# A change to a kernel

A Trainium2 kernel in raw Bass for eight cores. Each change is traced through the code before it is run; then its result is given, and at the end why.

## The inputs

From the reference program:

~~~python
D_MODEL = 2048
BATCH = 16
SEQ = 256
DEPTH = 1
DEC_BATCH = 4
DEC_SEQ = 2048
PAST_LEN = 512
GRID_W = 64
N_HEADS_A = 16
HEAD_DIM_A = 64
WIDTH_A = N_HEADS_A * HEAD_DIM_A
NA_ROWS = 8
NA_COLS = 16
N_GROUPS_B = 8
GROUP_DIM_B = 128
WIDTH_B = N_GROUPS_B * GROUP_DIM_B
CHUNK = 128
MIX_WIDTH = WIDTH_A + WIDTH_B
IN_WIDTH = 3 * WIDTH_A + 2 * WIDTH_B
D_FF = 5632
N_MOD = 9
EPS = 1e-6
Q_BLOCK = 128
NEG_INF = -1e30
def setup_inputs(seed: int = 0) -> dict:
    key = jax.random.key(seed)
    ks = jax.random.split(key, 26)
    f32 = jnp.float32
    D, L = D_MODEL, DEPTH
    def nrm(k, shape, s):
        return jax.random.normal(k, shape, f32) * s
    def gain(k, shape):
        return 1.0 + 0.01 * jax.random.normal(k, shape, f32)
    return {
        "x_prompt": nrm(ks[0], (BATCH, SEQ, D), 1.0),
        "x_sample": nrm(ks[1], (DEC_BATCH, DEC_SEQ, D), 1.0),
        "cache_k": nrm(ks[2], (DEC_BATCH, L, PAST_LEN, N_HEADS_A, HEAD_DIM_A), 1.0),
        "cache_v": nrm(ks[3], (DEC_BATCH, L, PAST_LEN, N_HEADS_A, HEAD_DIM_A), 1.0),
        "c": nrm(ks[4], (DEC_BATCH, D), 1.0),
        "c_ctx": nrm(ks[5], (D,), 1.0),
        "w_ada": nrm(ks[6], (L, D, N_MOD * D), 0.1 * D ** -0.5),
        "b_ada": nrm(ks[7], (L, N_MOD * D), 0.01),
        "ffn1_norm": gain(ks[8], (L, D)),
        "ffn1_w_gate": nrm(ks[9], (L, D, D_FF), D ** -0.5),
        "ffn1_w_up": nrm(ks[10], (L, D, D_FF), D ** -0.5),
        "ffn1_w_down": nrm(ks[11], (L, D_FF, D), D_FF ** -0.5),
        "mix_norm": gain(ks[12], (L, D)),
        "w_in": nrm(ks[13], (L, D, IN_WIDTH), D ** -0.5),
        "rpb": nrm(ks[14], (L, N_HEADS_A, 2 * NA_ROWS - 1, 2 * NA_COLS - 1), 0.1),
        "gmlp_norm": gain(ks[15], (L, WIDTH_B)),
        "w_s": nrm(ks[16], (L, N_GROUPS_B, CHUNK, CHUNK), CHUNK ** -0.5),
        "b_s": gain(ks[17], (L, N_GROUPS_B, CHUNK)),
        "out_norm_a": gain(ks[18], (L, WIDTH_A)),
        "out_norm_b": gain(ks[19], (L, WIDTH_B)),
        "w_out": nrm(ks[20], (L, MIX_WIDTH, D), MIX_WIDTH ** -0.5),
        "ffn2_norm": gain(ks[21], (L, D)),
        "ffn2_w_gate": nrm(ks[22], (L, D, D_FF), D ** -0.5),
        "ffn2_w_up": nrm(ks[23], (L, D, D_FF), D ** -0.5),
        "ffn2_w_down": nrm(ks[24], (L, D_FF, D), D_FF ** -0.5),
        "final_norm": gain(ks[25], (D,)),
    }
~~~

## The kernel

This version passes the check below. Parts that the changes do not touch are left out, as marked.

~~~python
import contextlib
import numpy as np
import concourse.bass as bass
import concourse.mybir as mybir
from concourse.bass_utils import run_bass_kernel_spmd
F32 = mybir.dt.float32
BF16 = mybir.dt.bfloat16
AF = mybir.ActivationFunctionType
ALU = mybir.AluOpType
AX = mybir.AxisListType
D = 2048
DFF = 5632
NFG = 22
# ... lines 14 to 37 left out
    def up(self, key):
        self.value += self.step
        self.at[key] = self.value
        return self.sem, self.step
# ... lines 42 to 57 left out
    def wait_ge(self, sig, key):
        value = 1 if self.first else sig.at[key]
        if self.first or self.met.get(sig, 0) < value:
            self.met[sig] = value
            self.h.wait_ge(sig.sem, value)
class Group:
    pass
def weave(main, *sides):
    state = [[gen, start, start, every, 0] for gen, start, every in sides]
    m = 0
    for _ in main:
        for s in state:
            while s[0] is not None and s[1] <= m:
                if next(s[0], "end") == "end":
                    s[0] = None
                s[4] += 1
                s[1] = s[2] + s[4] * s[3]
        m += 1
    for s in state:
        if s[0] is not None:
            for _ in s[0]:
                pass
# ... lines 80 to 82 left out
def ffn_order(nunits, lead):
    done = 0
# ... lines 85 to 133 left out
def mixin_plan(g):
# ... lines 135 to 140 left out
    def add(kind, **kw):
# ... lines 142 to 173 left out
        ev.bank = g.turn_bank % 8
# ... lines 175 to 179 left out
        elif kind in ("u", "vg"):
            free[ev.bank] = [("mx_ev_act", (ev.i, "cp"))]
        elif kind == "gs":
            free[ev.bank] = [("n_rstd", ("ms", 1, g.tiles_own.index(ev.tile)))]
# ... lines 184 to 253 left out
class Builder:
# ... lines 255 to 296 left out
    def f32(self, kb, n):
        off = int(kb * 256)
        assert off * 4 == kb * 1024 and off + n <= WORDS, (kb, n)
        return self.arena[:, off:off + n]
# ... lines 301 to 304 left out
    def bank(self, b, n=512):
        return self.ps[:, b * 512:b * 512 + n]
# ... lines 307 to 312 left out
    def site(self, name, sq, rstd, ntmp, Dn):
        z = Group()
# ... lines 315 to 320 stand in the diff
        self.ident = f32(0, 128)
        self.onesb = b16(0.5, 128)
        self.modT = f32(0.75, 288).rearrange("p (s m) -> p s m", s=2)
        self.coef = f32(1.875, 160).rearrange("p (s k c) -> p s k c", s=2, k=5)
        self.gains_t = f32(2.5, 64).rearrange("p (k c) -> p k c", k=4)
# ... lines 326 to 331 stand in the diff
        self.sq4 = [b16(H0 + 32 + 4 * k, 2048).rearrange("p (r t) -> p r t", r=4) for k in range(2)]
        self.xSH = f32(X0, 16 * 1280).rearrange("p (c t) -> p c t", c=16)
# ... lines 334 to 347 left out
        self.psq = b16(T0 + 8, 512).rearrange("p (c t) -> p c t", c=4)
        self.n2 = self.site("n2", [b16(T0 + k, 512) for k in range(4)],
# ... lines 350 to 355 stand in the diff
        g = self.GS = Group()
        g.name, g.isS, g.nsub_all, g.nts = "S", True, 10, 8
        g.tiles_all, g.tiles_own = self.sh, self.sh[:2]
        g.hsub = lambda dc, ts: hS[ts // 4][:, dc, (ts % 4) * 128:(ts % 4 + 1) * 128]
        g.n = self.n2
# ... lines 361 to 382 left out
        self.p1 = self.site("p1", None, [self.rstdP], [f32(72, 512), f32(82, 512)], D)
        self.p1.sets = (0, 0)
# ... lines 385 to 389 left out
        self.F1P.fin, self.F1P.fin_banks, self.F1P.sites = self.p2, (6,), ("p1",)
# ... lines 391 to 432 left out
        self.s2 = [self.tile("s%d" % k, 1, 512, lambda dc, k=k: self.xS2[:, dc, 512 * k:512 * k + 512],
                             lambda dc, k=k: h2[k][:, dc, :], 512 * k) for k in range(2)]
# ... lines 435 to 440 stand in the diff
        self.tp2 = self.tile("p", 0, 512, lambda dc: xP2[dc // 8][:, dc % 8, :], lambda dc: hP2[:, dc, :])
# ... lines 442 to 447 stand in the diff
        self.rstd4 = [f32(T0 + 10 + 0.125 * k, 4) for k in range(3)]
        self.fgain = f32(4, 2048)
        self.ostage = [f32(kb, 2048) for kb in [12, 20, 28] * 3 + [G0, G0 + 8, G0 + 16]]
    def ffn(self, name, which, tiles, gkb, akb, weights, gk, mode, lead):
        F = Group()
        F.name, F.which, F.tiles, F.weights, F.gk, F.mode, F.lead = name, which, tiles, weights, gk, mode, lead
        F.units = [(fg, t) for fg in range(NFG) for t in range(len(tiles))]
        F.wg = [self.b16(gkb + 4 * k, 2048).rearrange("p (c f) -> p c f", c=16) for k in range(3)]
        F.wu = [self.b16(gkb + 12 + 4 * k, 2048).rearrange("p (c f) -> p c f", c=16) for k in range(3)]
        F.wd = [self.b16(WD0 + 8 * k, 4096).rearrange("p (fc d) -> p fc d", fc=2) for k in range(2)]
        F.sg = self.f32(akb, 512)
        F.actb = [self.b16(akb + 2 + 2 * k, 1024).rearrange("p (fc t) -> p fc t", fc=2) for k in range(3)]
        F.fin = None
# ... lines 461 to 464 left out
            self.arena = es.enter_context(nc.sbuf_tensor("arena", [128, WORDS], F32))
# ... lines 466 to 486 left out
    def sp_program(self, e):
        S = self.S
# ... lines 489 to 499 left out
        for k in range(2):
            e.wait_ge(S("n_tmp"), ("n2", "s%d" % k, 15))
            e.h.dma_start(out=self.xscr[:, :, 512 * k:512 * k + 512], in_=self.xSH[:, :, 512 * k:512 * k + 512]).then_inc(
                *S("xs_out%d" % k, True).up("all"))
        e.wait_ge(S("n_tmp"), ("n2", "s2", 15))
# ... lines 505 to 509 left out
        e.wait_ge(S("n_h"), ("n2", "s2", 15))
# ... lines 511 to 517 left out
        e.wait_ge(S("mx_mm"), ("S", g.plan[-1].i))
        for k in range(4):
            e.h.dma_start(out=self.xP1[:, 4 * k:4 * k + 4, :], in_=self.xpscr[:, 4 * k:4 * k + 4, :]).then_inc(*S("xp_in%d" % k, True).up("p1"))
# ... lines 521 to 532 left out
        for ev in g.stores:
            e.wait_ge(S("mx_ev_" + ev.st), ("P", ev.i, "st"))
# ... lines 535 to 540 left out
        e.wait_ge(S("gm_out"), ("P", 3, 1, 0))
        e.wait_ge(S("mx_mm"), ("P", g.plan[-1].i))
# ... lines 543 to 548 left out
        e.wait_ge(S("fu_mm"), ("f2", len(self.F2.units) - 3, 1))
# ... lines 550 to 560 left out
    def sp_ph(self, e, k):
        S = self.S
        if k < 2:
            e.wait_ge(S("gv_vn"), ("S", 3))
        else:
            e.wait_ge(S("n_tmp"), ("p1", "p", 2 * k - 3))
        e.h.dma_start(out=self.phst[k % 2], in_=self.xpscr[:, 2 * k:2 * k + 2, :]).then_inc(*S("ph_in%d" % (k % 2), True).up(k))
    def sp_xs(self, e, k):
        S = self.S
        e.h.dma_start(out=self.xS2[:, 2 * k:2 * k + 2, :], in_=self.xscr[:, 2 * k:2 * k + 2, :]).then_inc(*S("xs_in%d" % k, True).up("all"))
    def sp_eb(self, e, k):
        S = self.S
# ... lines 573 to 576 left out
    def sp_prompt_in(self, e):
        S = self.S
        e.wait_ge(S("n_h"), ("n1", "s2", 15))
        for k in range(9):
# ... lines 581 to 585 left out
            if k:
                ts, half = divmod(k - 1, 2)
                e.wait_ge(S("pp_ev_act"), k - 1)
                e.wait_ge(S("pp_ev_dve"), k - 1)
                e.h.dma_start(out=self.xpscr[:, half * 8:half * 8 + 8, ts * 128:(ts + 1) * 128], in_=self.pout).then_inc(*S("pp_out", True).up(k - 1))
        e.wait_ge(S("pp_out", True), 7)
    def pool_program(self, e):
        S = self.S
        F = self.F1S
# ... lines 595 to 610 left out
        for si in range(5, 20):
            self.pool_slab(e, g, si)
            if si == 5:
                e.wait_ge(S("xs_out0", True), "all")
                e.wait_ge(S("xs_out1", True), "all")
                e.wait_ge(S("n_tmp"), ("n2", "s2", 15))
                e.h.dma_start(out=g.wsT, in_=self.w_sT_s.rearrange("p (g i) -> p g i", g=8)).then_inc(*S("ws_S", True).up("all"))
        vlast = [ev.i for ev in g.plan if ev.kind == "v"][-1]
        F = self.F1P
        done = self.slab_done(g)
        e.wait_ge(S("mx_mm"), ("S", vlast))
        e.h.dma_start(out=self.cvb, in_=self.cv.rearrange("(s p) c -> p s c", p=128)).then_inc(*S("cv_in", True).up("all"))
        for which, k, slab in ((0, 0, 15), (0, 1, 15), (0, 2, 16), (1, 0, 16), (1, 1, 17), (1, 2, 17)):
            self.pool_gu(e, F, which, k, ("S", done[slab]))
        self.pool_wd(e, F, 0, ("S", done[18]))
        self.pool_wd(e, F, 1, ("S", done[19]))
        weave(self.pool_ffn(e, F, self.GP), (self.pool_prefetch(e), 312, 14))
        g = self.GP
        e.wait_ge(S("sa_pv"), NS - 1)
        e.h.dma_start(out=g.wsT, in_=self.w_sT.rearrange("p (g i) -> p g i", g=8)).then_inc(*S("ws_P", True).up("all"))
        for si in range(5, 20):
# ... lines 632 to 656 stand in the diff
    def pool_out(self, e, t):
        S = self.S
        e.wait_ge(S("fg_in", True), "all")
        for st in range(4):
            o = self.ostage[4 * t + st]
            for q in range(4):
                if YSIDE[16 * t + 4 * st + q] == "act":
# ... lines 664 to 669 stand in the diff
        done = {ev.si: ev.i for ev in g.plan if ev.last_of_slab and ev.si is not None}
        if g.isS:
            kb = [ev.i for ev in g.plan if ev.kind == "kb"][-1]
            done.update({si: kb for si in range(4)})
        else:
            done.update({0: 0, 1: 0})
        return done
    def pool_slab(self, e, g, si):
        S = self.S
        if si >= 5:
            e.wait_ge(S("mx_mm"), (g.name, self.slab_done(g)[si - 5]))
# ... lines 681 to 684 left out
    def pool_wo(self, e, j):
        S = self.S
        slot = self.wo_slot(j)
        e.h.dma_start(out=self.wo[slot], in_=self.w_out[j % 8].rearrange("p (c f) -> p c f", c=16)).then_inc(
            *S("sl_in%d" % slot, True).up(("o", j)))
    def pool_prefetch(self, e):
        S = self.S
# ... lines 692 to 697 left out
        S = self.S
# ... lines 699 to 712 left out
        S = self.S
# ... lines 714 to 720 left out
    def pool_gu(self, e, F, up, hc, after):
        S = self.S
        if after is not None:
            e.wait_ge(S("mx_mm"), after)
        dst = (F.wu if up else F.wg)[hc % 3]
        e.h.dma_start(out=dst, in_=F.weights[up][hc].rearrange("p (c f) -> p c f", c=16)).then_inc(
            *S("%s_w%s%d" % (F.name, "gu"[up], hc % 3), True).up(hc))
    def pool_wd(self, e, F, fg, after):
        S = self.S
        if after is not None:
            e.wait_ge(S("mx_mm"), after)
        e.h.dma_start(out=F.wd[fg % 2], in_=F.weights[2][fg].rearrange("p (fc d) -> p fc d", fc=2)).then_inc(
            *S("%s_wd%d" % (F.name, fg % 2), True).up(fg))
    def pool_ffn(self, e, F, nxt):
        S, f = self.S, F.name
        nt = len(F.tiles)
        for what, u, i in ffn_order(len(F.units), F.lead):
            if what == "mark":
# ... lines 739 to 744 stand in the diff
                e.wait_ge(S("fd_mm"), (f, u, 15))
                if fg + 2 < NFG:
                    self.pool_wd(e, F, fg + 2, None)
                elif nxt is not None:
                    self.pool_slab(e, nxt, fg + 2 - NFG + 3)
            elif what == "gu" and i % 16 == 15:
                for fc, up in ([(0, 0), (0, 1), (1, 0), (1, 1)] if u == 0 else [(i // 32, i // 16 % 2)]):
                    if u == 0 and i < 63:
                        continue
                    hc = 2 * fg + fc
                    if hc + 3 < 2 * NFG:
                        e.wait_ge(S("fu_mm" if up else "fg_mm"), (f, u, fc))
                        self.pool_gu(e, F, up, hc + 3, None)
    def pe_program(self, e):
        S = self.S
# ... lines 760 to 774 left out
        e.wait_ge(S("fd_acc"), ("f1s", len(self.F1S.units) - 1, 15))
        for t in range(3):
            e.wait_ge(S("n_rstd"), ("n2", "s%d" % t))
# ... lines 778 to 780 left out
        weave(self.pe_ffn(e, self.F1P), (self.pe_attn_s(e), 0, 1.75))
        e.wait_ge(S("fd_acc"), ("f1p", len(self.F1P.units) - 1, 15))
        e.wait_ge(S("n_rstd"), ("p2", "p"))
        e.wait_ge(S("n_rstd"), ("ms", 0, 0))
        e.wait_ge(S("n_rstd"), ("ms", 0, 1))
        self.pe_mixin(e, self.GP)
        self.pe_mixin_end(e, self.GP)
        weave(self.pe_mixout(e, "S", self.s2, self.ms, 0, self.s3, (2, 3)), (self.pe_attn_p(e), 0, 2.5))
        run(self.pe_mixout(e, "P", [self.tp2], self.mp, 8, self.p3, (5,)))
        e.wait_ge(S("mo_acc"), ("P", 15, 0))
# ... lines 791 to 797 stand in the diff
            for k in range(a, b):
                self.pe_ada(e, k)
            yield
    def pe_x_in(self, e, ts):
        S = self.S
        e.wait_ge(S("x_in%d" % (ts % 3), True), ts)
        for q in range(4):
            k = 4 * ts + q
            if XPREV[k] is not None:
# ... lines 807 to 811 left out
    def pe_norm1(self, e, t, groups):
        S = self.S
        e.wait_ge(S("c_ones"), "all")
        n = self.sh[t].n
        if t:
            e.wait_ge(S("n_rstd"), ("n1", "s%d" % (t - 1)))
        for gr in groups:
            e.wait_ge(S("n_sq"), ("n1", t, gr))
# ... lines 820 to 822 left out
            mm.then_inc(*S("n_sum").up(("n1", t, gr)))
    def pe_ada(self, e, a):
        S = self.S
# ... lines 826 to 828 left out
        if a in (8, 16, 24, 28, 32, 48):
            e.wait_ge(S("mod_ev"), (16 + {8: 0, 16: 4, 24: 8, 28: 12, 32: 14, 48: 16}[a], 1))
        j = ADA[a]
        for dc in range(16):
# ... lines 833 to 843 left out
    def pe_prompt_in(self, e):
        S = self.S
        for k in range(9):
# ... lines 847 to 851 left out
            if k:
                e.wait_ge(S("pp_ev_act"), k - 1)
                e.wait_ge(S("pp_ev_dve"), k - 1)
# ... lines 855 to 864 left out
    def pe_prompt_sum(self, e, k, part):
        S = self.S
        ts, half = divmod(k, 2)
        if k == 0 and part == 0:
            e.wait_ge(S("n_rstd"), ("n1", "s2"))
# ... lines 870 to 874 left out
    def pe_stat(self, e, z, t, dc, n, bank, first, stop):
        S = self.S
        k = z.at_pe
        z.at_pe += 1
# ... lines 879 to 884 stand in the diff
        z.at_pe += 1
        e.wait_ge(S("n_sq"), (z.name, t, dc))
        for st in range(4):
            mm = e.h.matmul(self.bank(4 + t % 2)[:, 4 * t + st:4 * t + st + 1], lhsT=z.sq[k % 4][:, st * 128:(st + 1) * 128],
                            rhs=self.onesb[:, 0:1], start=dc == 0 and st == 0, stop=dc == 15 and st == 3, skip_group_check=True)
        mm.then_inc(*S("n_sum").up((z.name, t, dc)))
    def pe_ffn(self, e, F):
        S, f = self.S, F.name
        units = F.units
        downs, late = [], []
        for what, u, i in ffn_order(len(units), F.lead):
# ... lines 896 to 898 left out
            fg, t = units[u]
            T = F.tiles[t]
            n = T.n
            if what == "gu":
# ... lines 903 to 924 left out
                continue
            k = len(downs)
            if i == 0:
                e.wait_ge(S("%s_wd%d" % (f, fg % 2), True), fg)
# ... lines 929 to 931 left out
            for fc in range(2):
                mm = e.h.matmul(self.bank(2 + k % 2, n), lhsT=F.wd[fg % 2][:, fc, i * 128:(i + 1) * 128],
                                rhs=F.actb[u % len(F.actb)][:, fc, 0:n], start=fc == 0, stop=fc == 1)
# ... lines 935 to 940 stand in the diff
        for t, i in late:
            self.pe_ffn_stat(e, F, t, i)
    def pe_ffn_stat(self, e, F, t, dc):
        S = self.S
        T = F.tiles[t]
        if F is self.F2:
# ... lines 947 to 959 stand in the diff
            if ev.kind == "kb":
                T = ev.tile
                for dc in range(16):
                    e.wait_ge(S("n_h"), (g.n.name, T.name, dc))
                    for b in range(8):
                        si = b // 2
                        if dc == 0:
                            e.wait_ge(S("sl_in%d" % si, True), (nm, si))
                            for name, key in ev.prevs[b] or []:
                                e.wait_ge(S(name), (nm,) + key)
                        mm = e.h.matmul(self.bank(b, T.n), lhsT=g.slots[si][:, dc, (b % 2) * 128:(b % 2 + 1) * 128], rhs=T.h(dc),
                                        start=dc == 0, stop=dc == 15)
                mm.then_inc(*S("mx_mm").up((nm, ev.i)))
# ... lines 973 to 975 left out
            if ev.kind == "kc":
# ... lines 977 to 982 left out
                mm.then_inc(*S("mx_mm").up((nm, ev.i)))
                continue
            for name, key in ev.prev or []:
                e.wait_ge(S(name), key if name in ("gm_add", "n_rstd") else (nm,) + key)
            if ev.kind == "gs":
                t = g.tiles_own.index(ev.tile)
                for k in range(8):
                    e.wait_ge(S("n_sq"), ("ms", 1, t, k))
                    mm = e.h.matmul(self.bank(ev.bank), lhsT=self.onesb, rhs=self.gsq[k], start=k == 0, stop=k == 7)
                mm.then_inc(*S("n_sum").up(("ms", 1, t)))
                continue
            if ev.kind == "kx":
# ... lines 995 to 998 left out
                mm.then_inc(*S("mx_mm").up((nm, ev.i)))
                continue
            if ev.kind == "ck":
# ... lines 1002 to 1005 left out
                mm.then_inc(*S("mx_mm").up((nm, ev.i)))
# ... lines 1007 to 1025 left out
            mm.then_inc(*S("mx_mm").up((nm, ev.i)))
    def pe_mixin_end(self, e, g):
        S, nm = self.S, g.name
# ... lines 1029 to 1031 left out
        S, g = self.S, self.GS
# ... lines 1033 to 1062 left out
    def pe_half_norm(self, e, z, banks):
        S = self.S
        prior = None
        for gi in range(len(z.groups) + 1):
            for k in range(8):
                if prior is not None:
                    pg, pk = prior
                    sq = z.at_pe
                    z.at_pe += 1
                    e.wait_ge(S("n_sq"), (z.name,) + z.groups[pg] + (pk,))
                    e.h.matmul(self.bank(banks[pg]), lhsT=self.onesb, rhs=z.sq[sq % 4], start=pk == 0, stop=pk == 7).then_inc(
# ... lines 1074 to 1077 left out
        S, g = self.S, self.GP
# ... lines 1079 to 1104 left out
            yield
        yield from self.pe_half_norm(e, self.mp, (4, 5))
# ... lines 1107 to 1113 stand in the diff
            j = j0 + d // 2
            e.wait_ge(S("sl_in%d" % self.wo_slot(j), True), ("o", j))
            for t, T in enumerate(tiles):
                if cnt >= 2:
                    e.wait_ge(S("mo_acc"), keys[cnt - 2])
                for mc in range(16):
# ... lines 1120 to 1124 left out
                    if mc == 15:
                        mm.then_inc(*S("mo_mm").up((nm, d, t)))
                        keys.append((nm, d, t))
# ... lines 1128 to 1140 stand in the diff
        e.wait_ge(S("fd_acc"), ("f2", len(self.F2.units) - 3 + t, 15))
        for st in range(4):
            for q in range(4):
                k = 16 * t + 4 * st + q
                if YPREV[k] is not None:
                    pt, pr = divmod(YPREV[k], 16)
                    e.wait_ge(S("y_ev_" + YSIDE[YPREV[k]]), (pt,) + divmod(pr, 4))
                if YBANKS[k] == 4:
                    e.wait_ge(S("n_rstd"), ("fin", 2))
                for r in range(4):
                    mm = e.h.transpose(self.bank(YBANKS[k])[:, r * 128:(r + 1) * 128], T.x(4 * q + r)[:, st * 128:(st + 1) * 128], self.ident)
                mm.then_inc(*S("y_mm").up((t, st, q)))
                yield
    def act_program(self, e):
        S = self.S
# ... lines 1156 to 1158 left out
        s0, s1, s2 = self.sh
# ... lines 1160 to 1173 left out
        for a, b in MOD1:
            run(self.act_apply(e, self.n1, self.sh, range(a, b)))
        weave(self.act_ffn(e, self.F1S), (self.act_prompt_in(e), 160, 30))
        self.act_mixin(e, self.GS)
# ... lines 1178 to 1184 stand in the diff
        run(self.act_out(e, 2))
    def act_x_in(self, e, a, b):
        S = self.S
# ... lines 1188 to 1192 left out
    def act_norm1(self, e, t, ts, groups):
        S = self.S
# ... lines 1195 to 1197 left out
        for gr in groups:
            if gr >= 2:
                e.wait_ge(S("n_sum"), ("n1", t, gr - 2))
            elif t:
                e.wait_ge(S("n_sum"), ("n1", t - 1, gr + 2))
            e.h.activation(self.sq4[gr % 2][:, :, 0:n], self.xSH[:, 4 * gr:4 * gr + 4, 512 * t:512 * t + n], AF.Square).then_inc(
                *S("n_sq").up(("n1", t, gr)))
    def act_rstd1(self, e, t):
        n = self.sh[t].n
        e.wait_ge(self.S("n_sum"), ("n1", t, 3))
        self.act_rstd(e, self.n1.rstd[t][:, 0:n], self.bank(7, n), D, ("n1", "s%d" % t))
    def act_rstd(self, e, out, sums, Dn, key):
        S = self.S
        e.h.activation(out, sums, AF.Ln, scale=1.0 / Dn, bias=self.eps_t).then_inc(*S("n_ln").up(key))
        e.wait_ge(S("n_ln"), key)
        e.h.activation(out, out, AF.Exp, scale=-0.5).then_inc(*S("n_rstd").up(key))
    def act_apply(self, e, z, tiles, chunks=range(16)):
        S = self.S
        for T in tiles:
            if z is self.p1:
                e.wait_ge(S("gm_out"), ("S", 3, 1, 1))
            for dc in chunks:
                e.wait_ge(S("n_tmp"), (z.name, T.name, dc))
                e.h.activation(T.h(dc), z.ntmp[dc % 2][:, 0:T.n], AF.Identity, bias=self.mod(T.s, z.sets[1])[:, dc:dc + 1]).then_inc(
                    *S("n_h").up((z.name, T.name, dc)))
# ... lines 1223 to 1233 stand in the diff
            e.wait_ge(S("pp_tr"), k)
            if k:
                e.wait_ge(S("pp_out", True), k - 1)
            e.h.copy(self.pout[:, 0:4, :], self.bank(5).rearrange("p (r t) -> p r t", r=4)).then_inc(*S("pp_ev_act").up(k))
            yield
            for part in range(2):
                if part:
                    e.wait_ge(S("pp_sum"), (k, 0))
                elif k:
                    e.wait_ge(S("pp_sum"), (k - 1, 1))
                e.wait_ge(S("pp_ev_dve" if part else "pp_ev_act"), k)
                e.h.activation(self.psq, self.pout[:, 4 * part:4 * part + 4, :], AF.Square).then_inc(*S("pp_sq").up((k, part)))
# ... lines 1246 to 1248 left out
    def act_ffn(self, e, F):
        S, f = self.S, F.name
        units = F.units
        prior = None
        for what, u, i in ffn_order(len(units), F.lead):
            if what == "mark":
                yield
                continue
            fg, t = units[u]
            T = F.tiles[t]
            if what == "gu":
                if (u == 0 and i == 63) or (u > 0 and i % 32 == 15):
                    for fc in (range(2) if u == 0 else [i // 32]):
                        e.wait_ge(S("fg_mm"), (f, u, fc))
                        if prior is not None:
                            e.wait_ge(S("f_act"), prior)
                        e.h.activation(F.sg[:, 0:T.n], self.bank(2 * fc if u == 0 else 0, T.n), AF.Silu if F.mode == "silu" else AF.Tanh,
                                       scale=1.0 if F.mode == "silu" else 0.5).then_inc(*S("f_silu").up((f, u, fc)))
# ... lines 1267 to 1273 stand in the diff
                    e.wait_ge(S("sa_mix"), NS - 1)
                if F is self.F1S and t == 0 and i == 0:
                    e.wait_ge(S("pp_out", True), 7)
                self.act_square(e, F.fin, (F.fin.name, T.name if F is not self.F2 else t, i), T.x(i), T.n)
        if F.fin is not None:
            self.act_ffn_rstd(e, F, len(F.tiles) - 1)
    def act_ffn_rstd(self, e, F, t):
        S = self.S
        T, z = F.tiles[t], F.fin
        if F is self.F2:
            e.wait_ge(S("n_sum"), ("fin", t, 15))
            self.act_rstd(e, self.rstd4[t], self.bank(4 + t % 2)[:, 4 * t:4 * t + 4], D, ("fin", t))
            return
        e.wait_ge(S("n_sum"), (z.name, T.name, 15))
# ... lines 1288 to 1297 left out
    def act_mixin(self, e, g):
        S, nm = self.S, g.name
        tiles = list(g.tiles_all)
# ... lines 1301 to 1303 left out
        for ev in g.plan:
            if ev.kind == "kc":
                e.wait_ge(S("mx_mm"), (nm, ev.i))
# ... lines 1307 to 1310 left out
            if ev.kind == "kb":
                e.wait_ge(S("mx_mm"), (nm, ev.i))
# ... lines 1313 to 1320 left out
            if ev.kind == "u":
                e.wait_ge(S("mx_mm"), (nm, ev.i))
                e.h.activation(g.gu[:, 2 * (ev.si - 4) + ev.cc, ev.tile.tok:ev.tile.tok + ev.tile.n], self.bank(ev.bank, ev.tile.n),
                               AF.Gelu_apprx_tanh).then_inc(*S("mx_ev_act").up((nm, ev.i, "cp")))
            elif ev.kind == "vg":
                s, ts = ev.si - 8, ev.ts
                n = s * g.nts + ts
                e.wait_ge(S("mx_mm"), (nm, ev.i))
# ... lines 1329 to 1334 left out
                e.h.activation(g.gsq[n % 2], g.gv[s % 2][:, ts, :], AF.Square).then_inc(*S("gv_sq").up((nm, s, ts)))
# ... lines 1336 to 1340 left out
            elif ev.kind == "gsq":
                t = g.tiles_own.index(ev.tile)
                if t:
                    e.wait_ge(S("n_sum"), ("ms", 1, t - 1))
                for k in range(8):
                    e.wait_ge(S("gm_out"), (nm, k // 2, k % 2, t))
                    e.h.activation(self.gsq[k], g.gu[:, k, t * 512:t * 512 + 512], AF.Square).then_inc(*S("n_sq").up(("ms", 1, t, k)))
            elif ev.kind == "gs":
                t = g.tiles_own.index(ev.tile)
                e.wait_ge(S("n_sum"), ("ms", 1, t))
# ... lines 1351 to 1354 left out
            elif ev.kind in ("q", "v", "ck", "kx") and ev.side == "act":
                e.wait_ge(S("mx_mm"), (nm, ev.i))
                dst, src = self.mix_dst(g, ev)
                e.h.copy(dst, src).then_inc(*S("mx_ev_act").up((nm, ev.i, "cp")))
# ... lines 1359 to 1365 left out
            if ev.st == "act":
                e.wait_ge(S("mx_mm"), (nm, ev.i))
# ... lines 1368 to 1372 left out
        S = self.S
# ... lines 1374 to 1385 left out
        S = self.S
# ... lines 1387 to 1410 left out
    def act_half_norm(self, e, z):
        for gi in range(len(z.groups) + 1):
            for k in range(8):
                if gi and k == 2:
                    key = (z.name,) + z.groups[gi - 1]
                    e.wait_ge(self.S("n_sum"), key + (7,))
# ... lines 1417 to 1422 left out
        S = self.S
# ... lines 1424 to 1443 left out
    def act_mixout(self, e, nm, tiles, z):
        S = self.S
        for d in range(16):
            for t, T in enumerate(tiles):
                for _ in range(3):
                    yield
                e.wait_ge(S("mo_acc"), (nm, d, t))
                self.act_square(e, z, (z.name, T.name, d), T.x(d), T.n)
                yield
        for t, T in enumerate(tiles):
            e.wait_ge(S("n_sum"), (z.name, T.name, 15))
            self.act_rstd(e, z.rstd[t], self.bank((2 + t) if nm == "S" else 5, T.n), D, (z.name, T.name))
    def act_out(self, e, t):
        S = self.S
# ... lines 1458 to 1466 left out
    def out_place(self, e, t, st):
        S = self.S
        k = 4 * t + st
        e.wait_ge(S("n_rstd"), ("fin", t))
        e.wait_ge(S("fu_mm"), ("f2", len(self.F2.units) - 2, 1))
        if 3 <= k < 9:
            e.wait_ge(S("y_out%d" % (k % 3), True), k - 3)
        if k >= 9:
            e.wait_ge(S("fu_mm"), ("f2", len(self.F2.units) - 1, 1))
    def dve_program(self, e):
        S = self.S
        e.h.memset(self.eps_t, EPS).then_inc(*S("c_eps").up("all"))
        e.h.memset(self.onesb, 1.0).then_inc(*S("c_ones").up("all"))
        s0, s1, s2 = self.sh
# ... lines 1481 to 1484 left out
        run(self.dve_apply(e, self.n1, self.sh, range(*MOD1[0])))
        for k in range(1, 5):
            self.dve_mod1(e, k)
            run(self.dve_apply(e, self.n1, self.sh, range(*MOD1[k])))
        weave(self.dve_ffn(e, self.F1S), (self.dve_ada_side(e), 24, 7),
              (self.dve_ada_rest(e), 150, 8.25), (self.dve_prompt_in(e), 160, 30))
        self.dve_mixin(e, self.GS)
# ... lines 1492 to 1498 stand in the diff
        run(self.dve_out(e, 2))
    def dve_x_in(self, e, a, b):
        S = self.S
# ... lines 1502 to 1506 left out
    def dve_mod1(self, e, k):
        S = self.S
# ... lines 1509 to 1511 left out
        for s in range(2):
            e.wait_ge(S("mod_ev"), (16 + a, s))
            e.h.scalar_tensor_tensor(self.coef[:, s, 0, a:b], self.mod(s, 1)[:, a:b], 1.0, self.gains_t[:, 0, a:b], ALU.add, ALU.mult).then_inc(
                *S("coef").up(("n1", k, s)))
        e.wait_ge(S("coef"), ("n1", k, 1))
    def dve_ada(self, e, j0, j1, after):
        S = self.S
        e.wait_ge(S("ada_mm"), after)
        psv = self.bank(4)[:, 0:288].rearrange("p (j s) -> p j s", s=2)
        for s in range(2):
            e.h.tensor_tensor(self.modT[:, s, j0:j1], psv[:, j0:j1, s], self.bada_t[:, j0:j1], ALU.add).then_inc(*S("mod_ev").up((j0, s)))
    def dve_ada_side(self, e):
        S = self.S
# ... lines 1525 to 1527 left out
        for s in range(2):
            e.wait_ge(S("mod_ev"), (32, s))
# ... lines 1530 to 1532 left out
    def dve_ada_rest(self, e):
        S = self.S
# ... lines 1535 to 1537 left out
        for s in range(2):
            e.wait_ge(S("mod_ev"), (48, s))
            for kk, mi, gi in ((2, 4, 1), (3, 7, 2)):
# ... lines 1541 to 1546 stand in the diff
        for T in tiles:
            ti = int(T.name[1:] or 0) if T.name != "p" else 0
            e.wait_ge(S("n_rstd"), (z.name, T.name))
            for dc in chunks:
                if z is self.p1 and dc % 2 == 0:
                    e.wait_ge(S("ph_in%d" % (dc // 2 % 2), True), dc // 2)
                if z.count >= 2:
                    e.wait_ge(S("n_h"), z.tmps[z.count - 2])
                z.tmps.append((z.name, T.name, dc))
                z.count += 1
                e.h.scalar_tensor_tensor(z.ntmp[dc % 2][:, 0:T.n], T.x(dc), self.coef[:, T.s, z.sets[0], dc:dc + 1], z.rstd[ti][:, 0:T.n],
                                         ALU.mult, ALU.mult).then_inc(*S("n_tmp").up((z.name, T.name, dc)))
                yield
    def dve_prompt_in(self, e):
        S = self.S
        for k in range(8):
# ... lines 1563 to 1566 left out
            e.h.tensor_copy(self.pout[:, 4:8, :], self.bank(6).rearrange("p (r t) -> p r t", r=4)).then_inc(*S("pp_ev_dve").up(k))
# ... lines 1568 to 1570 left out
    def dve_ffn(self, e, F):
        S, f = self.S, F.name
# ... lines 1573 to 1575 left out
        for what, u, i in ffn_order(len(units), F.lead):
# ... lines 1577 to 1579 left out
            fg, t = units[u]
# ... lines 1581 to 1606 left out
            elif F is self.F1P:
                e.wait_ge(S("xp_in%d" % (i // 4), True), "p1")
            e.h.scalar_tensor_tensor(T.x(i), self.bank(2 + nd % 2, n), self.coef[:, T.s, F.gk, i:i + 1], T.x(i), ALU.mult, ALU.add).then_inc(
                *S("fd_acc").up((f, u, i)))
            nd += 1
    def dve_gate(self, e, F, u, fc):
        S = self.S
        n = F.tiles[F.units[u][1]].n
        e.wait_ge(S("f_silu"), (F.name, u, fc))
        e.h.scalar_tensor_tensor(F.sg[:, 0:n], F.sg[:, 0:n], 1.0, self.bank(2 * fc if u == 0 else 0, n), ALU.add, ALU.mult).then_inc(
            *S("f_s1").up((F.name, u, fc)))
    def dve_mixin(self, e, g):
        S, nm = self.S, g.name
        tiles = list(g.tiles_all)
# ... lines 1621 to 1625 left out
        for ev in g.plan:
            if ev.kind == "kc":
                e.wait_ge(S("mx_mm"), (nm, ev.i))
# ... lines 1629 to 1631 left out
            elif ev.kind == "kb":
                e.wait_ge(S("mx_mm"), (nm, ev.i))
# ... lines 1634 to 1641 left out
            elif ev.kind == "vg":
# ... lines 1643 to 1645 left out
                if s >= 2 and ts == 0:
                    e.wait_ge(S("n_rstd"), ("gv", nm, s - 2))
                e.h.tensor_reduce(g.gss[s % 2][:, 2 * ts:2 * ts + 2], g.gsq[n % 2].rearrange("p (g c) -> p g c", g=2), AX.X, ALU.add).then_inc(
# ... lines 1649 to 1651 left out
            elif ev.kind == "gm":
# ... lines 1653 to 1657 left out
                key = (nm, s, ev.gg, ev.half)
                e.h.tensor_tensor(g.gtmp[k].rearrange("p (s i) -> p s i", s=4), self.bank(ev.bank).rearrange("p (s i) -> p s i", s=4),
                                  g.bs[:, gr * 128:(gr + 1) * 128].unsqueeze(1).broadcast_to([128, 4, 128]), ALU.add).then_inc(
                    *S("gm_add").up(key))
                e.wait_ge(S("gm_add"), key)
                c0 = 512 * ev.half
                e.h.tensor_tensor(g.gu[:, gr, c0:c0 + 512], g.gtmp[k], g.gu[:, gr, c0:c0 + 512], ALU.mult).then_inc(*S("gm_out").up(key))
            elif ev.kind in ("q", "v", "ck", "kx") and ev.side == "dve":
                e.wait_ge(S("mx_mm"), (nm, ev.i))
                dst, src = self.mix_dst(g, ev)
                e.h.tensor_copy(dst, src).then_inc(*S("mx_ev_dve").up((nm, ev.i, "cp")))
# ... lines 1669 to 1677 left out
            if ev.st == "dve":
                e.wait_ge(S("mx_mm"), (nm, ev.i))
# ... lines 1680 to 1683 left out
    def dve_vn(self, e, g, s):
        S, nm = self.S, g.name
        e.wait_ge(S("n_rstd"), ("gv", nm, s))
# ... lines 1687 to 1696 left out
        S, g = self.S, self.GS
# ... lines 1698 to 1731 left out
    def dve_half(self, e, z, half, t, k, part, rstd):
        S = self.S
        e.wait_ge(S("n_rstd"), (z.name, half, t))
        part = part[:, k, t * 512:t * 512 + 512]
        e.h.scalar_tensor_tensor(part, part, self.gmix_t[:, 8 * half + k:8 * half + k + 1], rstd, ALU.mult, ALU.mult).then_inc(
            *S("n_hm").up((z.name, half, t, k)))
    def dve_attn_p(self, e):
        S, g = self.S, self.GP
# ... lines 1740 to 1748 left out
    def dve_mixout(self, e, nm, tiles):
        S = self.S
        cnt = 0
        for d in range(16):
            for t, T in enumerate(tiles):
                for _ in range(3):
                    yield
                e.wait_ge(S("mo_mm"), (nm, d, t))
                if nm == "S":
                    e.wait_ge(S("xs_in%d" % (d // 2), True), "all")
                else:
                    e.wait_ge(S("xp_in%d" % (d // 4), True), "p2")
                e.h.scalar_tensor_tensor(T.x(d), self.bank(cnt % 2, T.n), self.mod(T.s, 5)[:, d:d + 1], T.x(d), ALU.mult, ALU.add).then_inc(
                    *S("mo_acc").up((nm, d, t)))
                cnt += 1
                yield
    def dve_out(self, e, t):
        S = self.S
# ... lines 1767 to 1791 left out
    T = np.full((16, 2, 64, 20, 64), NEG, np.float32)
# ... lines 1793 to 1831 left out
    for core in range(N_CORES):
# ... lines 1833 to 1865 left out
    for core in range(N_CORES):
# ... lines 1867 to 1878 left out
~~~

## The check

Each version is built for the chip and then run in the instruction-level simulator with its race detector on. The run must end, and the outputs must be finite and agree with the reference within bounds. A version can fail by a data race, a semaphore race, a deadlock, NaN or inf, wrong values, a read of memory that it has not written, or a refusal by the build. The simulator fills memory that was never written with NaN and refuses most reads of bytes that still belong to an earlier tile.

## Change 1, to the kernel above

~~~diff
--- before.py
+++ after.py
@@ -315,6 +315,7 @@
         z.name, z.sq, z.rstd, z.ntmp, z.Dn = name, sq, rstd, ntmp, Dn
         z.at_pe = z.count = 0
         z.squares, z.tmps = [], []
+        z.pooled, z.adds = (), 0
         return z
     def layout(self):
         f32, b16 = self.f32, self.b16
@@ -326,6 +327,7 @@
         self.gmix_t = f32(2.75, 16)
         self.bada_t = f32(2.8125, 144)
         self.cvec_t = f32(3.375, 32)
+        self.ones32 = f32(2.8125, 128)
         self.scT = b16(3.5, 32)
         self.eps_t = f32(3.5625, 1)
         self.stage = [f32(kb, 2048) for kb in (WD0, WD0 + 8, G1 + 12)]
@@ -350,6 +352,8 @@
                             [f32(T0 + 4, 512), f32(T0 + 6, 512), f32(T0 + 8, 256)],
                             [f32(A0, 512), f32(A0 + 2, 512)], D)
         self.n2.sets = (2, 3)
+        self.n2.pooled = ("s0", "s1")
+        self.n2.at_pe = 30
         self.F1S = self.ffn("f1s", 1, self.sh, G0, A0, (self.w1g, self.w1u, self.w1d), 1, "silu", 9)
         self.F1S.actb += [b16(G1 + 12 + 2 * k, 1024).rearrange("p (fc t) -> p fc t", fc=2) for k in range(6)]
         self.F1S.fin, self.F1S.fin_banks, self.F1S.sites = self.n2, (5, 6, 7), ("n1", "n1", "n1")
@@ -435,6 +439,7 @@
         self.s3 = self.site("s3", [b16(T0 + k, 512) for k in range(4)], [f32(T0 + 4, 512), f32(T0 + 6, 512)],
                             [f32(116, 512), f32(118, 512)], D)
         self.s3.sets = (3, 6)
+        self.s3.pooled = ("s0", "s1")
         xP2 = [f32(100, 4096).rearrange("p (c t) -> p c t", c=8), f32(164, 4096).rearrange("p (c t) -> p c t", c=8)]
         self.xP2 = xP2
         hP2 = b16(180, 8192).rearrange("p (c t) -> p c t", c=16)
@@ -442,6 +447,7 @@
         self.p3 = self.site("p3", [b16(T0 + k, 512) for k in range(4)], [f32(T0 + 8, 512)],
                             [f32(T0 + 4, 512), f32(T0 + 6, 512)], D)
         self.p3.sets = (3, 6)
+        self.p3.pooled = ("p",)
         self.F2 = self.ffn("f2", 2, self.s2 + [self.tp2], G0, 116, (self.w2g, self.w2u, self.w2d), 4, "silu", 1)
         self.fin = self.site("fin", [b16(T0 + k, 512) for k in range(4)], None, None, D)
         self.F2.fin, self.F2.fin_banks, self.F2.sites = self.fin, (4, 4, 4), ("s3", "s3", "p3")
@@ -632,25 +638,31 @@
             self.pool_slab(e, g, si)
         done = self.slab_done(g)
         F = self.F2
-        for j in range(15):
-            if j < 5:
-                e.wait_ge(S("mx_mm"), ("P", done[15 + j]))
-            else:
-                e.wait_ge(S("mo_mm"), self.mo_key(j - 5))
+        for j in range(5):
+            e.wait_ge(S("mx_mm"), ("P", done[15 + j]))
             self.pool_wo(e, j)
-        e.wait_ge(S("mo_mm"), self.mo_key(10))
-        self.pool_gu(e, F, 0, 0, None)
-        self.pool_gu(e, F, 0, 1, None)
-        e.wait_ge(S("mo_mm"), self.mo_key(11))
-        self.pool_gu(e, F, 1, 0, None)
-        e.wait_ge(S("mo_mm"), self.mo_key(13))
-        self.pool_wo(e, 15)
-        self.pool_gu(e, F, 1, 1, None)
-        self.pool_gu(e, F, 0, 2, None)
-        self.pool_gu(e, F, 1, 2, None)
-        e.wait_ge(S("mo_mm"), self.mo_key(15))
-        self.pool_wd(e, F, 0, None)
-        self.pool_wd(e, F, 1, None)
+        for nm, tiles, z in (("S", self.s2, self.s3), ("P", [self.tp2], self.p3)):
+            for d in range(16):
+                if d % 2:
+                    k = d // 2 if nm == "S" else 8 + d // 2
+                    e.wait_ge(S("mo_mm"), self.mo_key(k))
+                    if k < 10:
+                        self.pool_wo(e, k + 5)
+                    elif k == 10:
+                        self.pool_gu(e, F, 0, 0, None)
+                        self.pool_gu(e, F, 0, 1, None)
+                    elif k == 11:
+                        self.pool_gu(e, F, 1, 0, None)
+                    elif k == 13:
+                        self.pool_wo(e, 15)
+                        self.pool_gu(e, F, 1, 1, None)
+                        self.pool_gu(e, F, 0, 2, None)
+                        self.pool_gu(e, F, 1, 2, None)
+                    elif k == 15:
+                        self.pool_wd(e, F, 0, None)
+                        self.pool_wd(e, F, 1, None)
+                for T in tiles:
+                    self.pool_add(e, z, T.name, d, T.n)
         run(self.pool_ffn(e, F, None))
         for t in range(3):
             self.pool_out(e, t)
@@ -664,6 +676,17 @@
                     e.wait_ge(S("y_ev_act"), (t, st, q))
                     i = e.h.tensor_tensor(o[:, q * 512:(q + 1) * 512], o[:, q * 512:(q + 1) * 512], self.fgain[:, q * 512:(q + 1) * 512], ALU.mult)
             i.then_inc(*S("y_gain").up((t, st)))
+    def pool_add(self, e, z, name, dc, n):
+        S = self.S
+        if dc == 0:
+            return
+        k = z.adds % 4
+        z.adds += 1
+        e.wait_ge(S("n_sq"), (z.name, name, dc))
+        if dc > 1:
+            e.wait_ge(S("sq_add"), (z.name, name, dc - 1))
+        acc = z.rstd[self.tile_no(name)][:, 0:n]
+        e.h.tensor_tensor(acc, acc, z.sq[k][:, 0:n], ALU.add).then_inc(*S("sq_add").up((z.name, name, dc)))
     def mo_key(self, j):
         return ("S", 2 * j + 1, 1) if j < 8 else ("P", 2 * (j - 8) + 1, 0)
     def slab_done(self, g):
@@ -739,6 +762,8 @@
                 yield
                 continue
             fg, t = F.units[u]
+            if what == "dn" and fg == NFG - 1 and F is self.F1S and t < 2:
+                self.pool_add(e, F.fin, "s%d" % t, i, F.tiles[t].n)
             if t != nt - 1:
                 continue
             if what == "dn" and i == 15 and (fg + 2 < NFG or nxt is not None):
@@ -791,7 +816,7 @@
         for t in ("s0", "s1"):
             e.wait_ge(S("n_rstd"), ("s3", t))
         N = len(self.F2.units)
-        weave(self.pe_ffn(e, self.F2), (self.pe_out(e, 0), 16 * (N - 1) + 6, 0.6), (self.pe_out(e, 1), 16 * N + 6, 0.7))
+        weave(self.pe_ffn(e, self.F2), (self.pe_p3(e), 2, 1), (self.pe_out(e, 0), 16 * (N - 1) + 6, 0.6), (self.pe_out(e, 1), 16 * N + 6, 0.7))
         run(self.pe_out(e, 2))
     def pe_ada_early(self, e):
         for a, b in ((16, 24), (24, 28), (28, 32)):
@@ -879,6 +904,15 @@
         e.wait_ge(S("n_sq"), (z.name, t, dc))
         e.h.matmul(self.bank(bank, n), lhsT=self.onesb, rhs=z.sq[k % 4][:, 0:n], start=first, stop=stop).then_inc(
             *S("n_sum").up((z.name, t, dc)))
+    def pe_p3(self, e):
+        self.pe_pooled(e, self.p3, "p", 512, 5)
+        yield
+    def pe_pooled(self, e, z, name, n, bank):
+        S = self.S
+        e.wait_ge(S("c_ones32"), "all")
+        e.wait_ge(S("sq_add"), (z.name, name, 15))
+        e.h.matmul(self.bank(bank, n), lhsT=self.ones32, rhs=z.rstd[self.tile_no(name)][:, 0:n], start=True, stop=True).then_inc(
+            *S("n_sum").up((z.name, name, 15)))
     def pe_stat_out(self, e, z, t, dc):
         S = self.S
         k = z.at_pe
@@ -935,6 +969,10 @@
             downs.append((f, u, i))
             mm.then_inc(*S("fd_mm").up((f, u, i)))
             if F.fin is not None and fg == NFG - 1:
+                if F is self.F1S and t and i == (2 if t == 1 else 11):
+                    self.pe_ffn_pooled(e, F, t - 1)
+                if F is self.F1S and t < 2:
+                    continue
                 late.append((t, i))
                 if len(late) > 2:
                     self.pe_ffn_stat(e, F, *late.pop(0))
@@ -947,13 +985,13 @@
             self.pe_stat_out(e, F.fin, t, dc)
             return
         if F is self.F1S and dc == 0:
-            if t < 2:
-                e.wait_ge(S("pp_ev_act" if t == 0 else "pp_ev_dve"), 7)
-            else:
-                e.wait_ge(S("n_rstd"), ("p1", "p"))
+            e.wait_ge(S("n_rstd"), ("p1", "p"))
         if F is self.F1P and dc == 0:
             e.wait_ge(S("sa_cp"), NS - 1)
         self.pe_stat(e, F.fin, T.name, dc, T.n, F.fin_banks[t], dc == 0, dc == 15)
+    def pe_ffn_pooled(self, e, F, t):
+        e.wait_ge(self.S("pp_ev_act" if t == 0 else "pp_ev_dve"), 7)
+        self.pe_pooled(e, F.fin, F.tiles[t].name, F.tiles[t].n, F.fin_banks[t])
     def pe_mixin(self, e, g):
         S, nm = self.S, g.name
         for ev in g.plan:
@@ -1107,7 +1145,7 @@
     def pe_mixout(self, e, nm, tiles, zin, j0, z, banks):
         S = self.S
         cnt = 0
-        keys, late = [], []
+        keys = []
         if nm == "P":
             e.wait_ge(S("mo_acc"), ("S", 15, 1))
         for d in range(16):
@@ -1128,13 +1166,10 @@
                     if mc % 4 == 3 and mc < 15:
                         yield
                 cnt += 1
-                late.append((T, t, d))
-                if len(late) > 1:
-                    T1, t1, d1 = late.pop(0)
-                    self.pe_stat(e, z, T1.name, d1, T1.n, banks[t1], d1 == 0, d1 == 15)
+                if nm == "P" and d == 1:
+                    for k in range(2):
+                        self.pe_pooled(e, self.s3, "s%d" % k, 512, 2 + k)
                 yield
-        for T1, t1, d1 in late:
-            self.pe_stat(e, z, T1.name, d1, T1.n, banks[t1], d1 == 0, d1 == 15)
     def pe_out(self, e, t):
         S = self.S
         T = self.F2.tiles[t]
@@ -1178,7 +1213,7 @@
         weave(self.act_ffn(e, self.F1P), (self.act_attn_s(e), 0, 1.75))
         self.act_mixin(e, self.GP)
         weave(self.act_mixout(e, "S", self.s2, self.s3), (self.act_attn_p(e), 0, 2.5))
-        weave(self.act_mixout(e, "P", [self.tp2], self.p3), (self.act_apply(e, self.s3, self.s2), 0, 1.9))
+        weave(self.act_mixout(e, "P", [self.tp2], self.p3), (self.act_apply(e, self.s3, self.s2), 11, 1.6))
         N = len(self.F2.units)
         weave(self.act_ffn(e, self.F2), (self.act_apply(e, self.p3, [self.tp2]), 0, 1.5),
               (self.act_out(e, 0), 16 * (N - 1) + 6, 0.6), (self.act_out(e, 1), 16 * N + 6, 0.7))
@@ -1223,11 +1258,17 @@
                 yield
     def act_square(self, e, z, key, src, n):
         S = self.S
+        if key[1] in z.pooled and key[2] == 0:
+            e.h.activation(z.rstd[self.tile_no(key[1])][:, 0:n], src, AF.Square).then_inc(*S("n_sq").up(key))
+            return
         k = len(z.squares)
         if k >= 4:
-            e.wait_ge(S("n_sum"), z.squares[k - 4])
+            before = z.squares[k - 4]
+            e.wait_ge(S("sq_add" if before[1] in z.pooled else "n_sum"), before)
         z.squares.append(key)
         e.h.activation(z.sq[k % 4][:, 0:n], src, AF.Square).then_inc(*S("n_sq").up(key))
+    def tile_no(self, name):
+        return 0 if name == "p" else int(name[1:])
     def act_prompt_in(self, e):
         S = self.S
         for k in range(8):
@@ -1267,7 +1308,7 @@
                         prior = (f, u, fc)
                 continue
             if F.fin is not None and fg == NFG - 1:
-                if t and i == 5:
+                if t and i == (14 if F is self.F1S and t == 2 else 5):
                     self.act_ffn_rstd(e, F, t - 1)
                 e.wait_ge(S("fd_acc"), (f, u, i))
                 if F is self.F1P and i == 0:
@@ -1492,7 +1533,7 @@
         weave(self.dve_ffn(e, self.F1P), (self.dve_attn_s(e), 0, 1.75))
         self.dve_mixin(e, self.GP)
         weave(self.dve_mixout(e, "S", self.s2), (self.dve_attn_p(e), 0, 2.5))
-        weave(self.dve_mixout(e, "P", [self.tp2]), (self.dve_apply(e, self.s3, self.s2), 0, 1.9))
+        weave(self.dve_mixout(e, "P", [self.tp2]), (self.dve_apply(e, self.s3, self.s2), 11, 1.6))
         N = len(self.F2.units)
         weave(self.dve_ffn(e, self.F2), (self.dve_apply(e, self.p3, [self.tp2]), 0, 1.5),
               (self.dve_out(e, 0), 16 * (N - 1) + 6, 0.6), (self.dve_out(e, 1), 16 * N + 6, 0.7))
@@ -1541,6 +1582,8 @@
                 e.h.scalar_tensor_tensor(self.coef[:, s, kk, :], self.mod(s, mi), 1.0, self.gains_t[:, gi, :], ALU.add, ALU.mult)
             e.h.tensor_scalar(self.coef[:, s, 4, :], self.mod(s, 8), 0.5, None, ALU.mult).then_inc(*S("coef").up("rest" if s else "rest0"))
         e.wait_ge(S("coef"), "rest")
+        e.wait_ge(S("mod_ev"), (48, 1))
+        e.h.memset(self.ones32, 1.0).then_inc(*S("c_ones32").up("all"))
         yield
     def dve_apply(self, e, z, tiles, chunks=range(16)):
         S = self.S
~~~

### Trace

1. Hunks in order.
 - `site`: fields `pooled`, `adds`.
 - `layout`: `ones32` at 2.8125 KiB, 128 words; `n2` pools s0 and s1 and starts `at_pe` at 30; `s3` pools s0 and s1; `p3` pools p.
 - `pool_program`: the w_out, gate, up and down loads are re-threaded through a loop that also calls `pool_add`.
 - `pool_add`: Pool adds `z.sq[k]` into `z.rstd`, signalling `sq_add`.
 - `pool_ffn`: adds during the last down group of F1S.
 - PE: `pe_p3`, `pe_pooled`, `pe_ffn_pooled` replace per-chunk stat matmuls (banks 5, 6 for n2; 2, 3 for s3; 5 for p3); the `pe_mixout` stats go.
 - ACT: `act_square` sends dc 0 into `rstd`; the rstd of n2 tile 1 moves from i=5 to i=14; the s3 apply weave moves to (11, 1.6).
 - DVE: same weave; memset of `ones32`, `c_ones32`.

2. `ones32` covers words 720 to 847. `bada_t = f32(2.8125, 144)` covers 720 to 863, so they alias. Does a bias read remain? `dve_ada` reads `bada_t` on DVE, and the memset follows `e.wait_ge(S("mod_ev"), (48, 1))`, the printed waits' last range. `cvec_t` begins at word 864. PE waits for `c_ones32` before reading. Closed.

3. Is the memset issued early enough that PE, stopping on `c_ones32` in F1S, does not starve DVE? The side is `(self.dve_ada_rest(e), 150, 8.25)`. Taking one step per column, 48 to 143 gives 96 steps: 150 + 792 = 942. F1S has 66 units of about 16 marks, 1056, and the first pooled matmul comes in unit 64's down phase. The side's yields are left out; the printed spacing fits.

4. Ring indices, n2. ACT squares s0 in order: dc 0 into `rstd[0]`, dc 1..15 into squares 0..14; s1 takes 15..29; s2 takes 30..45. Pool's `adds` runs 0..29 in the same order. PE skips s0 and s1 by `continue` and starts `at_pe` at 30, so s2 dc 0 reads slot 30%4 = 2, which ACT wrote. Reuse: square 4 waits `sq_add` of square 0; square 30 waits `sq_add` of square 26 (s1 dc 12); square 34 waits `n_sum` of s2 dc 0. The last is issued when PE reaches i=2. All agree.

5. Accumulator order. dc 1: Pool waits `n_sq` of dc 1; ACT is strict FIFO and n_sq counts its completions, so dc 0's write into `rstd` is covered. dc 2 waits `sq_add` of dc 1; a middle dc 8 waits 7; dc 15 waits 14. The Trainium skill's GPSIMD page warns that consecutive Pool instructions are no barrier between cores; that wait covers it. Operands are SBUF only, fp32 and bf16, legal for Pool. For s3, ACT and Pool both walk d outer, t inner; slots 0..29 match.

6. PE pooled for n2. t=1, i=2: waits `pp_ev_act` 7 (bank 5), then `sq_add` s0 15, whose chain is ACT dc 15 of s0 after `fd_acc` of unit 63; all earlier than PE's place. t=2, i=11: bank 6 after `pp_ev_dve` 7, `sq_add` s1 15. ACT reads tile 0's sum at t=1, i=5 and tile 1's at t=2, i=14. ACT at i=13 waits `n_sum` of s2 dc 9, which PE issues at i=11 just after the pooled matmul. No cycle. Bank 7 still waits `n_rstd` of p1.

7. Arithmetic: an fp32 ones matrix 128x128 times a 128x512 accumulator gives the partition sum on all partitions, 512 fp32, one bank. `start=True, stop=True` clears and overwrites. `act_rstd` then overwrites `rstd` only after `n_sum`, so PE's read has ended.

8. Pool loads. j 0..4 as before. `mo_key(k)` for odd d: S d=1 gives k=0, then wo 5; S d=15 gives k=7, wo 12; P d=1 gives k=8, wo 13; P d=5 gives k=10 and two gates; k=11 one up; k=13 wo 15 and three more; k=15 both downs. Each earlier load keeps its earlier guard. Can an add block a load that PE needs? An add at d waits n_sq of d, which needs `mo_acc` of d; slot j+5 lies five pairs ahead. No cycle.

9. s3 sums now come in `pe_mixout` "P" after d=1, while ACT's tail of `act_mixout` "S" waits `n_sum` s3. Could ACT hold back attention work that PE needs first? ACT's main has 16*2*4 = 128 yields; the side at spacing 2.5 gets steps at m = 0, 2.5, ... 127.5 excluded, which is 51 calls. PE must finish `pe_attn_p` before "P". If `act_attn_p` needs more than 51 calls, the rest follows the blocked wait and it hangs. Its body is left out. The half norm counts (groups+1)*8, 24 for two groups, leaving 27 for the attention. Nothing printed exceeds that.

10. Weave (11, 1.6): main "P" has 64 yields; calls at m ≥ 11 + 1.6k, k = 0..32, give 33 calls: 32 applies plus the end. So all s3 applies precede ACT's wait for `n_sum` p3. PE issues that one in F2 at mark 2, by `pe_p3`, needing `sq_add` p 15; Pool issues that add before `pool_ffn`. Unit 0 of F2 needs s3's h only. DVE's first apply at m=11 has done d=0..2, and PE's pooled matmuls stand after d=1. Acyclic.

11. Shared bytes. `p3.sq` and `s3.sq` are both T0..T0+4. `p3.squares` starts empty, so no ring wait guards the first four writes; but ACT has already waited `n_sum` of both s3 tiles, each behind `sq_add` 15. `fin.sq` is guarded the same way by p3's `n_sum`. `p3.ntmp` over `s3.rstd` (T0+4, T0+6) is written by DVE after it waits `n_rstd` of p3, which ACT signals only after it has waited `n_tmp` of every s3 chunk. Banks 2, 3 are reused in F2 unit 0 after the printed `n_rstd` waits for s3.

12. Is the earlier write of the accumulators safe? n2's dc 0 comes after `e.wait_ge(S("pp_out", True), 7)`. s3's dc 0 now writes T0+4..T0+8 beside `attn_p`; the buffers of `mp` are left out, so no occupant can be named.

13. Every count, slot, bank and guard printed agrees. The riskiest new access is s3's sum taken in "P" with the ring shared by p3, closed by ACT's `n_sum` wait behind `sq_add` 15. The unseen parts include the yields of step 3's side, the length of `act_attn_p` and what, if anything, `mp` keeps at T0+4. The forecast is that the version passes.

Verdict before the run: it passes the check (chance of passing: 66 in 100).

### Result

The version passed the check. It also gave the right result on a Trainium2 chip.

## Why change 1 passed

A near version failed with a data race:

~~~text
RaceCondition: Single-core race (core 0)
WRITE(arena) without proper synchronization with prior op READ(arena) which is PE instruction #8952, but this WRITE is only synchronized with PE instructions through #8951.
Prior Instruction I-10686 :  PE Matmult out=[dt.float32@ps_set+3584:[[4096, 128], [1, 256]]] in=[dt.bfloat16@arena_set+100352:[[106400, 128], [1, 256]], dt.bfloat16@arena_set+256:[[106400, 128], [1, 128]]] start_tensor_calc=True stop_tensor_calc=False tile_size=(128, 128) tile_position=(0, 0)  update:S[n_sum]++1
[cut]
~~~

From that version to this one:

~~~diff
--- before.py
+++ after.py
@@ -354,4 +354,5 @@
         self.n2.sets = (2, 3)
         self.n2.pooled = ("s0", "s1")
+        self.n2.at_pe = 30
         self.F1S = self.ffn("f1s", 1, self.sh, G0, A0, (self.w1g, self.w1u, self.w1d), 1, "silu", 9)
         self.F1S.actb += [b16(G1 + 12 + 2 * k, 1024).rearrange("p (fc t) -> p fc t", fc=2) for k in range(6)]
@@ -1166,5 +1167,5 @@
                         yield
                 cnt += 1
-                if nm == "P" and d == 2:
+                if nm == "P" and d == 1:
                     for k in range(2):
                         self.pe_pooled(e, self.s3, "s%d" % k, 512, 2 + k)
@@ -1213,5 +1214,5 @@
         self.act_mixin(e, self.GP)
         weave(self.act_mixout(e, "S", self.s2, self.s3), (self.act_attn_p(e), 0, 2.5))
-        weave(self.act_mixout(e, "P", [self.tp2], self.p3), (self.act_apply(e, self.s3, self.s2), 0, 1.9))
+        weave(self.act_mixout(e, "P", [self.tp2], self.p3), (self.act_apply(e, self.s3, self.s2), 11, 1.6))
         N = len(self.F2.units)
         weave(self.act_ffn(e, self.F2), (self.act_apply(e, self.p3, [self.tp2]), 0, 1.5),
@@ -1533,5 +1534,5 @@
         self.dve_mixin(e, self.GP)
         weave(self.dve_mixout(e, "S", self.s2), (self.dve_attn_p(e), 0, 2.5))
-        weave(self.dve_mixout(e, "P", [self.tp2]), (self.dve_apply(e, self.s3, self.s2), 0, 1.9))
+        weave(self.dve_mixout(e, "P", [self.tp2]), (self.dve_apply(e, self.s3, self.s2), 11, 1.6))
         N = len(self.F2.units)
         weave(self.dve_ffn(e, self.F2), (self.dve_apply(e, self.p3, [self.tp2]), 0, 1.5),
~~~

It holds because PE and ACT agree on which of the four square buffers holds each chunk of tile s2. In `n2`, chunk 0 of a pooled tile goes straight into `rstd`, so s0 and s1 put 15 + 15 = 30 squares through ACT's ring, and s2's chunk 0 is square 30, slot 2. PE skips s0 and s1, so its counter must start at 30. `self.n2.at_pe = 30` does that.

ACT's reuse guard counts the same way. Square 34, the next in slot 2, waits `n_sum` of square 30, which PE signals after reading that slot.

The near version lacks that line. Its other three differing lines concern `s3` in the "P" mix-out, not `n2`'s ring or bank 7, so they do not make this race. By the printed code they are a separate fault that the run did not reach. With the weave at 0, DVE's first s3 apply waits `n_rstd` before DVE signals `mo_acc` of d=0. That `n_rstd` waits for PE's pooled matmul after d=2, and PE's d=2 waits for that same `mo_acc`. Its message names a PE matmul with a 256-wide bf16 operand, output offset 3584 (bank 7), `start_tensor_calc=True` and an `n_sum` update. That fits s2's chunk 0, issued from `pe_stat` with k = 0, hence slot 0. ACT's next write to slot 0 is square 32 (chunk 2), whose reuse guard waits only `sq_add` of square 28; its wait for `fd_acc` of chunk 2 reaches PE's down matmul just before that read, not the read. The write is cut, so square 32 is likely the other party. The message states the deciding rule: a write needs synchronization with the prior read. The slot arithmetic comes from the code. PE would also have summed the wrong squares.

The trace in hindsight. The forecast was right. Step 4 decided it: 30 pooled squares, s2 starting in slot 2, square 30 behind square 26's add, square 34 behind s2 chunk 0. Those numbers recount correctly. 

Step 13 ranked s3's shared ring as riskiest; the near run points to the access that step 4 closed. Step 3 rested on left-out yields, step 9 on the unseen `act_attn_p` and a guess of two groups, step 12 on unseen `mp` buffers. The pass shows that the first two do not hang in the simulator and that its detector reports no conflict in step 12's region. The chip run gave the right result, on which the simulator pass alone says nothing.

To carry over. When some tiles leave a shared buffer ring for another consumer, recount the slot index at which the remaining consumer starts, and check that the producer's reuse wait covers the read by the engine that actually reads that slot, directly or through another engine that has waited for it.
